# A change to a kernel

A Trainium2 kernel in Tile for eight cores. Each change is traced through the code before it is run; then its result is given, and at the end why.

## The inputs

From the reference program:

~~~python
D_MODEL = 1024
BATCH = 1
SEQ = 256
DEPTH = 2
CTX_LEN = 256
GRID_W = 64
N_MIXERS = 2
N_HGRN = (DEPTH + 1) // 2
N_MAMBA = DEPTH // 2
EPS = 1e-6
HG_HEADS = 8
HG_KDIM = 128
HG_VDIM = D_MODEL // HG_HEADS
HG_KEY = HG_HEADS * HG_KDIM
HG_CHUNK = 16
HG_IN = 3 * HG_KEY + 2 * D_MODEL
HG_SPLITS = [HG_KEY, HG_KEY + D_MODEL, 2 * HG_KEY + D_MODEL, 3 * HG_KEY + D_MODEL]
MB_EXPAND = 2
MB_INNER = MB_EXPAND * D_MODEL
MB_HEADDIM = 64
MB_HEADS = MB_INNER // MB_HEADDIM
MB_GROUPS = 8
MB_HPG = MB_HEADS // MB_GROUPS
MB_STATE = 128
MB_GN = MB_GROUPS * MB_STATE
MB_CONV = 3
MB_CONV_CH = MB_INNER + 2 * MB_GN
MB_CHUNK = 64
MB_IN = MB_INNER + MB_CONV_CH + 2 * MB_HEADS
D_FF = 2816
kernel_name = 'hybrid_hgrn2_mamba2_prefix_dit'
_drawn_inputs = setup_float32
def setup_float32(seed: int = 0) -> dict:
    key = jax.random.key(0)
    ks = jax.random.split(key, 24)
    nrm = lambda k, shape, s: jax.random.normal(k, shape, jnp.float32) * s
    D = D_MODEL
    dt0 = jnp.exp(jax.random.uniform(ks[15], (N_MAMBA, 2, MB_HEADS), jnp.float32)
                  * (math.log(0.1) - math.log(0.001)) + math.log(0.001))
    return {
        'x': nrm(ks[0], (BATCH, SEQ, D), 1.0),
        'c': nrm(ks[1], (BATCH, D), 1.0),
        'ctx': nrm(ks[2], (BATCH, CTX_LEN, D), 1.0),
        'c_ctx': nrm(ks[3], (D,), 1.0),
        'ada_w': nrm(ks[4], (DEPTH, D, 6 * D), D ** -0.5),
        'ada_b': nrm(ks[5], (DEPTH, 6 * D), 0.02),
        'pre_norm': 1.0 + nrm(ks[6], (DEPTH, 2, D), 0.05),
        'post_norm': 1.0 + nrm(ks[7], (DEPTH, 2, D), 0.05),
        'hg_w_in': nrm(ks[8], (N_HGRN, D, HG_IN), D ** -0.5),
        'hg_w_out': nrm(ks[9], (N_HGRN, D, D), D ** -0.5),
        'hg_norm': 1.0 + nrm(ks[10], (N_HGRN, D), 0.05),
        'hg_lb_logits': nrm(ks[11], (2, N_HGRN + 1, HG_KEY), 0.5),
        'mb_w_in': nrm(ks[12], (N_MAMBA, D, MB_IN), D ** -0.5),
        'mb_conv_w': nrm(ks[13], (N_MAMBA, MB_CONV, MB_CONV_CH), MB_CONV ** -0.5),
        'mb_conv_b': nrm(ks[14], (N_MAMBA, MB_CONV_CH), 0.02),
        'mb_dt_bias': dt0 + jnp.log(-jnp.expm1(-dt0)),
        'mb_a_log': jnp.log(jax.random.uniform(ks[16], (N_MAMBA, 2, MB_HEADS), jnp.float32, 1.0, 16.0)),
        'mb_d': 1.0 + nrm(ks[17], (N_MAMBA, MB_HEADS), 0.1),
        'mb_norm': 1.0 + nrm(ks[18], (N_MAMBA, MB_INNER), 0.05),
        'mb_w_out': nrm(ks[19], (N_MAMBA, MB_INNER, D), MB_INNER ** -0.5),
        'ffn_w_up': nrm(ks[20], (DEPTH, D, 2 * D_FF), D ** -0.5),
        'ffn_conv_w': nrm(ks[21], (DEPTH, 3, 3, D_FF), 1.0 / 3.0),
        'ffn_conv_b': nrm(ks[22], (DEPTH, D_FF), 0.02),
        'ffn_w_down': nrm(ks[23], (DEPTH, D_FF, D), D_FF ** -0.5),
    }
def setup_float32(seed=0):
    import zlib
    import numpy as np
    out = dict(_drawn_inputs(seed))
    spreads = {}
    factors = {'mb_conv_b': 6.017, 'mb_d': 19.395, 'ffn_conv_b': 5.205}
    for name, (base, spread) in spreads.items():
        noise = np.random.default_rng([zlib.crc32(name.encode()), seed]).standard_normal(out[name].shape)
        drawn = base * np.exp(spread * noise) if base else spread * noise
        out[name] = jnp.asarray(drawn.astype(out[name].dtype))
    for name, factor in factors.items():
        out[name] = (out[name] * factor).astype(out[name].dtype)
    return out
def setup_inputs():
    return {k: jnp.asarray(v).astype(jnp.bfloat16) for k, v in setup_float32(0).items()}
~~~

## The kernel

This version passes the check below. Parts that the changes do not touch are left out, as marked.

~~~python
import ml_dtypes
import numpy as np
import concourse.bass as bass
from concourse import mybir
BF = mybir.dt.bfloat16
F32 = mybir.dt.float32
U8 = mybir.dt.uint8
AF = mybir.ActivationFunctionType
OP = mybir.AluOpType
ALL = ("core_a", "core_b", "hbm")
EPS = 1e-6
GROUPS = [list(range(8))]
def input_shard_spec():
    return {
        "c": (None, ALL),
        "c_ctx": (ALL,),
        "ada_w": (None, ALL, None),
        "hg_norm": (None, ALL),
        "hg_lb_logits": (None, None, ALL),
        "ffn_conv_w": (None, None, None, ALL),
        "ffn_conv_b": (None, ALL),
        "mb_norm": (None, ALL),
        "mb_d": (None, ALL),
        "mb_dt_bias": (None, None, ALL),
        "mb_a_log": (None, None, ALL),
    }
def _constants():
# ... lines 28 to 69 left out
def kernel(tc, ins, outs):
    from contextlib import ExitStack
    E = mybir.EngineType
    with ExitStack() as ctx:
        ctx.enter_context(tc.manual_schedule(engines={E.Activation, E.Pool, E.SP, E.PE, E.DVE}))
        _kernel(ctx, tc, ins, outs)
def _kernel(ctx, tc, ins, outs):
    from contextlib import ExitStack
    nc = tc.nc
    V, S, PE, G, SY = nc.vector, nc.scalar, nc.tensor, nc.gpsimd, nc.sync
# ... lines 80 to 82 left out
    def new_phase(name):
        phase[0].close()
        phase[0] = ExitStack()
        phase[1] = phase[0].enter_context(tc.sbuf_pool(name=name, bufs=1, reuse_waits="tile"))
    pp = ctx.enter_context(tc.psum_pool(name="pp", bufs=8))
    ncount = [0]
    def W(shape, dt, tag, name=None):
        ncount[0] += 1
        return wp.tile(shape, dt, name=name or f"{tag}_{ncount[0]}", tag=tag)
    def A(shape, dt, tag, bufs=None):
        ncount[0] += 1
        return phase[1].tile(shape, dt, name=f"{tag}_{ncount[0]}", tag=tag, bufs=bufs)
    def P(name, dt=F32, shape=None):
        ncount[0] += 1
        return pp.tile(shape or ([128, 512] if dt == F32 else [128, 1024]), dt, name=f"ps_{name}_{ncount[0]}", tag="ps")
    def mm(out, lhsT, rhs, start=True, stop=True, skip=False):
        return PE.matmul(out, lhsT=lhsT, rhs=rhs, start=start, stop=stop, skip_group_check=skip)
    def bc(apv, n):
        return apv.unsqueeze(len(apv.shape)).to_broadcast([*apv.shape, n])
    new_phase("phA")
    T_EXP, T_SILU, T_SIG = "natural_log_exp_and_others", "silu_and_others", "sigmoid_and_others"
# ... lines 104 to 115 left out
    K = lambda n: cst[:, off[n][0]:off[n][0] + off[n][1]]
# ... lines 117 to 121 left out
    hgw = W([128, 8, 5, 128], BF, "w12")
    hgs = ins["hg_w_in"][0].rearrange("(k p) (s h c) -> s p k h c", p=128, s=5, h=8)
    xown = A([64, 1024], BF, "xown")
    msk = W([128, 256], U8, "msk")
    hd = W([128, 20], BF, "hd")
    S.dma_start(out=pc1[:, 0:1], in_=ins["c"].rearrange("o p -> p o"))
    SY.dma_start(out=adaw[:, 0, 0:2048], in_=ins["ada_w"][0, :, 0:2048])
    SY.dma_start(out=cst[:, 0:256], in_=cbf_d[:, 0:256])
    S.dma_start(out=pc1[:, 1:2], in_=ins["c_ctx"].rearrange("(p o) -> p o", o=1))
    SY.dma_start(out=xnat[:, 2:4, :], in_=ins["ctx"][0].rearrange("(i p) c -> p i c", p=128))
    SY.dma_start(out=xnat[:, 0:2, :], in_=ins["x"][0].rearrange("(i p) c -> p i c", p=128))
    S.preload_act_table_set(T_SILU)
    G.dma_start(out=p1[32:128, :], in_=row(ins["ada_b"][:]))
    G.dma_start(out=p1[0:32, :], in_=row(ins["pre_norm"][:]))
    G.dma_start(out=p2[0:1, :], in_=ins["hg_norm"][:, :])
    G.dma_start(out=p2[1:5, :], in_=ins["hg_lb_logits"].rearrange("d i c -> (d i) c"))
    G.dma_start(out=p2[65:97, :], in_=row(ins["post_norm"][:]))
    pid = SY.partition_id()
    def load_hgw(si):
        SY.dma_start(out=hgw[:, :, si, :], in_=hgs[si][:, :, bass.ds(pid, 1), :].rearrange("p k h c -> p k (h c)"))
    V.memset(scr[:, 2], 0.0)
    att = A([128, 2, 4, 128], BF, "att")
# ... lines 144 to 151 left out
    V.memset(epst[:, 1:2], 1.0)
    upv = ins["ffn_w_up"].rearrange("l (k p) (h c) -> l h p k c", p=128, h=2)
    dnv = ins["ffn_w_down"].rearrange("l (r c) n -> l r c n", r=8)
    mbv = ins["mb_w_in"][0].rearrange("(k p) c -> p k c", p=128)
    mbov = ins["mb_w_out"][0].rearrange("(r p) c -> p r c", p=128)
    def pace(after):
        SY.dma_start(out=pcs[:, 0:after.shape[-1]], in_=after)
    def load_up(l, up, h):
        SY.dma_start(out=up[:, :, h, :], in_=upv[l, h][:, :, bass.ds(pid * 352, 352)])
    def load_da(da, l, mt, a, b):
        SY.dma_start(out=da[:, mt, a:b], in_=dnv[l, a:b, mt * 128:mt * 128 + 128, :].rearrange("r p n -> p r n"))
    def load_db(db, l, a, b):
        SY.dma_start(out=db[:, a:b], in_=dnv[l, a:b, 256:352, :].rearrange("r p n -> p r n"))
    def load_mbw(mbw, o, n, src):
        SY.dma_start(out=mbw[:, :, o:o + n], in_=mbv[:, :, bass.ds(src, n)])
    MA = 32
    MC = (0, MA, 96, 192)
    modp = [W([128, 8, b - a], F32, f"modp{a}") for a, b in zip(MC, MC[1:])]
    mods = W([128, 192], F32, "mods")
    NPX = ((0, 1), (1, 3), (3, 5), (5, 8))
# ... lines 172 to 175 left out
    def hpk(st, k):
        i = next(i for i, (a, b) in enumerate(NPX) if a <= k < b)
        return hps[st][i][:, :, k - NPX[i][0], :]
# ... lines 179 to 187 left out
    def gather(dst, src, pat="R p f -> S p R f"):
        sem = sems.pop()
        i = cc.remote_dma_broadcast_einops(dst, src, remote_sem=sem, repeat=pat)
        cc.wait_inc(sem, i, acquire=[dst])
    def a2a(dst, src, pat="R p S f -> S p R f"):
        sem = sems.pop()
        i = cc.remote_dma_broadcast_einops(dst, src, remote_sem=sem, rearrange=pat)
        cc.wait_inc(sem, i, acquire=[dst])
    def warm(n, cols=512):
        pw = P("warm")
        for _ in range(n):
            mm(pw[:, 0:cols], zer[:], cst[:, 0:cols])
# ... lines 200 to 203 left out
    def ada(part):
        c0, c1 = MC[part:part + 2]
        pa = P("ada")
        for j in range(c0 // 2, c1 // 2):
            o = j * 2 - c0
            mm(pa[:, o:o + 2], adaw[:, j // 48, (j % 48) * 128:(j % 48) * 128 + 128], sct[:])
        return pa
    def ada_take(part, pa):
        c0, c1 = MC[part:part + 2]
        if part == 0:
            tp1 = P("tp1", BF)
            PE.transpose(tp1[:, 0:128], p1[:, :], ident)
            V.tensor_copy(p1T[:], tp1[:, 0:128])
        mo = A([128, c1 - c0], F32, f"mo{part}")
        V.scalar_tensor_tensor(mo[:].rearrange("p (j s) -> p j s", s=2), bc(p1T[:, 32 + c0 // 2:32 + c1 // 2], 2), 0.125,
                               pa[:, 0:c1 - c0].rearrange("p (j s) -> p j s", s=2), OP.mult, OP.add)
        return mo
    def ada_sum(part):
        V.tensor_reduce(mods[:, MC[part]:MC[part + 1]], modp[part][:].rearrange("p r c -> p c r"),
                        mybir.AxisListType.X, OP.add)
# ... lines 224 to 241 left out
    SY.dma_start(out=msk[:], in_=cmask_d[:])
    load_hgw(1)
    SY.dma_start(out=xown[0:32, :], in_=ins["x"][0, bass.ds(pid * 32, 32), :])
    SY.dma_start(out=xown[32:64, :], in_=ins["ctx"][0, bass.ds(pid * 32, 32), :])
    load_hgw(4)
    def load_fconv(mt):
        w = wd3[mt]
        SY.dma_start(out=p2[5 + mt * 18:5 + mt * 18 + 18, 0:w],
                     in_=ins["ffn_conv_w"][:, :, :, mt * 128:mt * 128 + w].rearrange("l a b c -> (l a b) c"))
        SY.dma_start(out=p2[59 + mt * 2:61 + mt * 2, 0:w], in_=ins["ffn_conv_b"][:, mt * 128:mt * 128 + w])
    load_fconv(0)
    SY.dma_start(out=cst[:, 256:], in_=cbf_d[:, 256:])
    load_fconv(1)
    SY.dma_start(out=adaw[:, 0, 2048:], in_=ins["ada_w"][0, :, 2048:])
    load_fconv(2)
    mbdt = W([128, 8, 2, 32], BF, "mbdt")
    mcw, mcb = ins["mb_conv_w"][0], ins["mb_conv_b"]
    SY.dma_start(out=adaw[:, 1], in_=ins["ada_w"][1])
    hgo = W([128, 8, 1024], BF, "w16")
    SY.dma_start(out=hgo[:], in_=ins["hg_w_out"][0].rearrange("(r p) c -> p r c", p=128))
    up0 = W([128, 8, 2, 352], BF, "up")
    load_up(0, up0, 0)
# ... lines 264 to 269 left out
    def fold(l, i):
        V.scalar_tensor_tensor(am[l][i][:], modv[l][:, 3 * i + 1], 1.0, bc(pre[:, l, i], 2), OP.add, OP.mult)
    def fold_more(l, i):
        V.tensor_tensor(gm[l][i][:], modv[l][:, 3 * i + 2], bc(post[:, l, i], 2), OP.mult)
        if (l, i) != (0, 0):
            V.tensor_copy(shb[l][i][:], sh(l, i))
# ... lines 276 to 290 left out
    def fproj(d, k):
        mm(fps[d][:], hgw[:, k, 2 + d, :], hT[:, k, :], k == 0, k == 7)
# ... lines 293 to 319 left out
    def proj(p_, si, ks):
        for k in ks:
            mm(p_[:], hgw[:, k, si, :], hT[:, k, :], k == 0, k == 7)
# ... lines 323 to 338 left out
    def kgate(d):
        V.tensor_scalar(kT[:, d], sg[:, d], lbt[:, 4 + d:5 + d], lbt[:, 2 + d:3 + d], OP.mult, OP.add)
# ... lines 341 to 343 left out
    def vproj(tiles):
        for i in tiles:
            for k in range(8):
                mm(vp[:, i * 128:i * 128 + 128], hT[:, k, i * 128:i * 128 + 128], hgw[:, k, 1, :], k == 0, k == 7)
    lfT = A([128, 2, 4, 128], BF, "lfT")
    def lf_t(d):
        tpl = P("lfT", BF)
        for i in range(4):
            PE.transpose(tpl[:, i * 128:i * 128 + 128], lf[:, d, i * 128:i * 128 + 128], ident)
        V.tensor_copy(lfT[:, d].rearrange("p i t -> p (i t)"), tpl[:, 0:512])
# ... lines 354 to 361 left out
    EX = A([128, 2, 4, 16], F32, "EX")
    EXb = A([128, 2, 4, 16], BF, "EXb")
    EP = [A([128, 512], BF, f"EP{d}") for d in range(2)]
    EN = [A([128, 512], BF, f"EN{d}") for d in range(2)]
    KB = scr[:, 2].rearrange("p (d i j s) -> p d i j s", d=2, i=4, j=4)
# ... lines 367 to 370 left out
    def blocks(d, o, n):
        v = KB[:, d].rearrange("p i j s -> p i (j s)")[:, :, o:o + (n - 1) * 160 + 32]
        return bass.AP(v.tensor, v.offset, [list(v.ap[0]), list(v.ap[1]), [160, n], [1, 32]])
    def decayed(eng, d, dl, c0):
        n = 4 - dl
        sc_ = bc(EXb[:, d, :, c0:c0 + n], 32)
        if d == 0:
            eng.tensor_tensor(blocks(d, dl * 128, n), blocks(d, 0, n), sc_, OP.mult)
        else:
            eng.tensor_tensor(blocks(d, dl * 32, n), blocks(d, dl * 160, n), sc_, OP.mult)
    def khT_(d):
        tpk = P("khT", BF)
        for i in range(4):
            PE.transpose(tpk[:, i * 128:i * 128 + 128], kh[:, d, i * 128:i * 128 + 128], ident)
        S.copy(khT[:, d].rearrange("p i t -> p (i t)"), tpk[:, 0:512])
    for d in range(2):
# ... lines 387 to 400 left out
        V.tensor_tensor(kh[:, d].rearrange("p (i j s) -> p i j s", i=4, j=4), blocks(d, 0, 4),
                        bc(EXb[:, d, :, 10:14], 32), OP.mult)
        decayed(G, d, 3, 5)
        decayed(G, d, 2, 3)
# ... lines 405 to 407 left out
    for d in range(2):
        V.tensor_tensor(qc[:, d].rearrange("p i j s -> p (i j s)"), qs[:], EP[d][:], OP.mult)
        G.tensor_tensor(qh[:, d], qc[:, d], bc(EXb[:, d, :, 6:10], 32), OP.mult)
        decayed(V, d, 1, 0)
    gp = P("g")
# ... lines 413 to 453 left out
    for d in range(2):
        V.copy_predicated(att[:, d], msk[:, d * 128:d * 128 + 128].unsqueeze(1).to_broadcast([128, 4, 128]),
                          pts[d][:].rearrange("p (i t) -> p i t", i=4))
        V.scalar_tensor_tensor(s3[d][:], s2f[d][:], EX[:, d, scan[d][2], 14:15], pus[d][:, 256:384], OP.mult, OP.add)
# ... lines 458 to 496 left out
    load_up(0, up0, 1)
    load_da(da0, 0, 1, 0, 6)
    warm(6)
    HD = 6
    def out_tiles(name, tok):
        t = [P(name) for _ in range(2)]
        at = lambda d: t[d >= HD][:, (d - (d >= HD) * HD) * tok:(d - (d >= HD) * HD) * tok + tok]
        views = [(x[:, 0:(b - a) * tok].rearrange("p (d t) -> p d t", t=tok), a, b)
                 for x, a, b in zip(t, (0, HD), (HD, 8))]
        return at, views
    at, py = out_tiles("y", 64)
    for d in range(8):
        for r in range(8):
            mm(at(d), hgo[:, r, d * 128:d * 128 + 128], rg[:, r, :], r == 0, r == 7)
    idb = lambda n: ident.unsqueeze(1).to_broadcast([128, n, 128])
    def dgo(mt, t):
        return t if mt == 1 else (9 + t if mt == 2 else 15 + t)
    def conv_diag(l, part, dgf):
        for mt, t0, t1 in (((1, 0, 9), (2, 3, 6) if l == 0 else (2, 0, 9)), ((0, 3, 6),))[part]:
            b0, o = 5 + mt * 18 + l * 9, dgo(mt, t0)
            G.tensor_tensor(dgf[:, o:o + t1 - t0], idb(t1 - t0), bc(p2T[:, b0 + t0:b0 + t1], 128), OP.mult)
        return dgf
    def rstd_of(src, nd, tok, scale, tag, dt=F32):
        pm = P("ms")
        for d in range(nd):
            mm(pm[:, 0:tok], ones, src[:, d, :], d == 0, d == nd - 1)
        r_ = A([128, tok], F32, tag, bufs=2)
        r = r_ if dt == F32 else A([128, tok], dt, tag + "b", bufs=2)
        S.activation(r_[:], pm[:, 0:tok], AF.Ln, bias=epst[:, 0:1], scale=scale)
        S.activation(r[:], r_[:], AF.Exp, scale=-0.5)
        return r
    sent = {}
    def post_norm(views, tok, ns, gmv):
        v4 = lambda t: t.rearrange("p d (s t) -> p d s t", s=ns)
        sq = A([128, 8, tok], BF, f"nsq{tok}")
        p1_ = A([128, 8, tok], BF, f"np{tok}")
        for yv, a, b in views:
            S.activation(sq[:, a:b], yv, AF.Square)
            V.tensor_tensor(v4(p1_[:, a:b]), v4(yv), bc(gmv[:, a:b, 0:ns], tok // ns), OP.mult)
        return p1_, rstd_of(sq, 8, tok, 1.0 / 1024, "r1", BF)
    def norm_stage(views, tok, ns, gmv, amv, st, fill=None):
        n2 = tok // ns
        v4 = lambda t: t.rearrange("p d (s t) -> p d s t", s=ns)
        warm(1)
        p1_, r = post_norm(views, tok, ns, gmv)
        if fill:
            warm(2)
            fill[0]()
        warm(5 if fill else 8)
        sq2 = A([128, 8, tok], BF, f"nsq2{tok}")
        p2_ = A([128, 8, tok], F32, f"npb{tok}")
        parts = ((V, 0, 3), (V, 3, 6), (G, 6, 8))
        for eng, a, b in parts:
            eng.tensor_tensor(p1_[:, a:b], p1_[:, a:b], r[:].unsqueeze(1).to_broadcast([128, b - a, tok]), OP.mult)
        for eng, a, b in parts:
            eng.tensor_tensor(xres[:, a:b, 0:tok], xres[:, a:b, 0:tok], p1_[:, a:b], OP.add)
        V.tensor_tensor(sq2[:, 3:6], xres[:, 3:6, 0:tok], xres[:, 3:6, 0:tok], OP.mult)
        for a, b in ((0, 3), (6, 8)):
            S.activation(sq2[:, a:b], xres[:, a:b, 0:tok], AF.Square)
        for eng, a, b in parts:
            eng.tensor_tensor(v4(p2_[:, a:b]), v4(xres[:, a:b, 0:tok]), bc(amv[:, a:b, 0:ns], n2), OP.mult)
        r2 = rstd_of(sq2, 8, tok, 1.0 / 1024, "r2")
        if len(fill or ()) > 2:
            fill[2]()
        warm(9)
        for i, (a, b) in enumerate(NPX):
            hsend = A([128, b - a, tok], BF, f"hs{tok}{i}")
            V.tensor_tensor(hsend[:], p2_[:, a:b], r2[:].unsqueeze(1).to_broadcast([128, b - a, tok]), OP.mult)
            sent["h"] = hsend[0:1, b - a - 1, 0:32]
            gather(hps[st][i][:].rearrange("p r d t -> p r (d t)"), hsend[:].rearrange("p d t -> p (d t)"))
        return fill[1]() if fill else None
    def up_bias(l, up):
        box = []
        def gemv():
            pb = P("ub")
            for h in range(2):
                for mt in range(3):
                    w, c = wd3[mt], (h * 3 + mt) * 2
                    for k in range(8):
                        mm(pb[0:w, c:c + 2], up[:, k, h, mt * 128:mt * 128 + w], shb[l][1][:, k, :], k == 0, k == 7)
            box.append(pb)
        def take():
            pb = box[0]
            ub = W([128, 6, 2], F32, "ub")
            h2 = lambda t: t.rearrange("p (h c) -> p h c", h=2)
            ubf = ub[:].rearrange("p c s -> p (c s)")
            V.tensor_copy(h2(ubf)[:, :, 0:4], h2(pb[:, 0:12])[:, :, 0:4])
            V.tensor_copy(h2(ubf)[0:96, :, 4:6], h2(pb[0:96, 0:12])[:, :, 4:6])
            return ub
        return gemv, take
    def ffn(l, up, dn, st, dgf, ub):
        S.preload_act_table_set(T_SILU)
        ns = 2 if l == 0 else 1
        tok = 32 * ns
        N = 8 * tok
        hv = lambda k: hpk(st, k).rearrange("p r (s t) -> p s r t", s=ns)
        vw = lambda ps: ps[:, 0:N].rearrange("p (s r t) -> p s r t", s=ns, r=8)
        pa = [P("a") for _ in range(3)]
        for k in range(8):
            for mt in range(3):
                w = wd3[mt]
                mm(vw(pa[mt])[0:w], up[:, k, 0, mt * 128:mt * 128 + w], hv(k), k == 0, k == 7)
        for mt in range(3):
            w = wd3[mt]
            S.activation(apx[mt][0:w, 1:5, 1:65], pa[mt][0:w, 0:256].rearrange("p (a b) -> p a b", a=4), AF.Identity,
                         bias=ub[0:w, mt, 0:1])
            if ns == 2:
                S.activation(apc[mt][0:w, 1:257], pa[mt][0:w, 256:512], AF.Identity, bias=ub[0:w, mt, 1:2])
        da, db = dn
        order = (1, 0, 2) if ns == 2 else (1, 2, 0)
        accs = {}
        def tap(eng, mt, t):
            w = wd3[mt]
            if t == 0:
                accs[mt] = A([128, 256], F32, f"acc{mt}")
            src = apx[mt][0:w, t // 3:t // 3 + 4, t % 3:t % 3 + 64]
            b = 5 + mt * 18 + l * 9 + t
            o, wt = accs[mt][0:w].rearrange("p (a b) -> p a b", a=4), p2T[0:w, b:b + 1]
            if t == 0:
                eng.tensor_scalar(o, src, wt, None, OP.mult)
            else:
                eng.scalar_tensor_tensor(o, src, wt, o, OP.mult, OP.add)
        if ns == 2:
            seq = [(0, 0), (0, 1), (0, 2)] + [x for t in range(6) for x in ((0, t + 3), (2, t))] + [(2, t) for t in (6, 7, 8)]
            cuts = (0, 11, 16, 18)
        else:
            seq = [(0, t) for t in range(9)]
            cuts = (0, 6, 9, 9)
        def taps(n):
            for mt, t in seq[cuts[n]:cuts[n + 1]]:
                tap(V, mt, t)
        taps(0)
        pvs, pcs_ = {}, {}
        def vproj_(mt):
            w = wd3[mt]
            pvs[mt] = P("v")
            for k in range(8):
                mm(vw(pvs[mt])[0:w], up[:, k, 1, mt * 128:mt * 128 + w], hv(k), k == 0, k == 7)
        def conv(mt):
            w = wd3[mt]
            if mt or ns == 2:
                pcs_[mt] = P("cv")
            if mt == 1 or (mt == 2 and ns == 1):
                for t in range(9):
                    mm(pcs_[mt][0:w, 0:256].rearrange("p (a b) -> p a b", a=4), dgf[0:w, dgo(mt, t), 0:w],
                       apx[mt][0:w, t // 3:t // 3 + 4, t % 3:t % 3 + 64], t == 0, t == 8)
            if ns == 2:
                for t in range(3):
                    mm(pcs_[mt][0:w, 256:512], dgf[0:w, dgo(mt, 3 + t), 0:w], apc[mt][0:w, t:t + 256], t == 0, t == 2)
        def send(mt):
            w = wd3[mt]
            sv = A([128, 512], F32, "sv", bufs=2)
            cb_ = p2T[0:w, 59 + mt * 2 + l:60 + mt * 2 + l]
            if mt in accs:
                S.activation(sv[0:w, 0:256], accs[mt][0:w], AF.Silu, bias=cb_)
                if ns == 2:
                    S.activation(sv[0:w, 256:512], pcs_[mt][0:w, 256:512], AF.Silu, bias=cb_)
            else:
                S.activation(sv[0:w, 0:N], pcs_[mt][0:w, 0:N], AF.Silu, bias=cb_)
            snd = A([w, 8, tok], BF, f"snd{mt}{tok}")
            for s in range(ns):
                V.scalar_tensor_tensor(snd[:, :, s * 32:s * 32 + 32], vw(pvs[mt])[0:w, s], ub[0:w, 3 + mt, s:s + 1],
                                       vw(sv)[0:w, s], OP.add, OP.mult)
            sent["f"] = snd[0:1, 7, 0:32]
            a2a(rf[l][mt][:], snd[:])
        a, b, c = order
        vproj_(a)
        conv(a)
        conv(b)
        vproj_(b)
        conv(c)
        vproj_(c)
        send(a)
        if l == 0:
            pace(sent["f"])
            load_db(db, 0, 3, 6)
        taps(1)
        send(b)
        if l == 0:
            pace(sent["f"])
            load_db(db, 0, 6, 8)
        taps(2)
        send(c)
        S.preload_act_table_set(T_EXP)
        at, py = out_tiles("yf", tok)
        for yv, d0, d1 in py:
            mm(yv, zer[:], cst[:, 0:(d1 - d0) * tok], True, False, True)
        for mt in order:
            last = mt == order[2]
            for r, d in [(r, d) for d in range(8) for r in range(8)] if last else [(r, d) for r in range(8) for d in range(8)]:
                wt = da[:, mt, r, d * 128:d * 128 + 128] if mt < 2 else db[:, r, d * 128:d * 128 + 128]
                mm(at(d), wt, rf[l][mt][:, r, :], False, last and r == 7, True)
        return py
    dgf0 = conv_diag(0, 0, W([128, 21, 128], BF, "dgf"))
    new_phase("phB")
    ub0 = norm_stage(py, 64, 2, gm[0][0], am[0][1], 0, up_bias(0, up0))
    conv_diag(0, 1, dgf0)
    ada_sum(2)
    for i in range(2):
        fold(1, i)
        fold_more(1, i)
    pace(sent["h"])
    load_da(da0, 0, 1, 6, 8)
    load_da(da0, 0, 0, 0, 4)
    load_da(da0, 0, 0, 4, 8)
    db0 = W([96, 8, 1024], BF, "w16")
    load_db(db0, 0, 0, 3)
    mbw = W([128, 8, 768], BF, "w12")
    p3T = W([128, 18], F32, "p3T")
    dgm = W([128, 4, 3, 128], BF, "dgm")
    wdt = W([128, 8, 8], BF, "wdt")
    dI = W([128, 4, 128], BF, "dI")
    mb = W([128, 6, 2], F32, "mb")
    pidv = V.partition_id()
    py = ffn(0, up0, (da0, db0), 0, dgf0, ub0)
    pace(sent["f"])
    SY.dma_start(out=mbdt[:], in_=mbv[:, :, 6144:6208].rearrange("p k (d h) -> p k d h", d=2))
    V.tensor_copy(wdt[:].rearrange("p k (d j) -> p k d j", d=2), mbdt[:, :, :, bass.ds(pidv * 4, 4)])
    load_mbw(mbw, 256, 128, pid * 128 + 4096)
    load_mbw(mbw, 384, 128, pid * 128 + 5120)
    load_mbw(mbw, 0, 256, pid * 256 + 2048)
    SY.dma_start(out=p3[0:6, :], in_=mcw[:, bass.ds(pid * 256, 256)].rearrange("t (a c) -> a t c", a=2))
    SY.dma_start(out=p3[12:14, :], in_=mcb[:, bass.ds(pid * 256, 256)].rearrange("o (a c) -> (o a) c", a=2))
    for ct in range(2, 4):
        o = pid * 128 + ct * 1024
        SY.dma_start(out=p3[ct * 3:ct * 3 + 3, :], in_=mcw[:, bass.ds(o, 128)])
        SY.dma_start(out=p3[12 + ct:13 + ct, :], in_=mcb[:, bass.ds(o, 128)])
    SY.dma_start(out=p3[16:18, :], in_=row(ins["mb_norm"][:]))
    SY.dma_start(out=hd[:, 0:8], in_=ins["mb_dt_bias"].rearrange("o d j -> o (d j)").to_broadcast([128, 8]))
    SY.dma_start(out=hd[:, 8:16], in_=ins["mb_a_log"].rearrange("o d j -> o (d j)").to_broadcast([128, 8]))
    SY.dma_start(out=hd[:, 16:20], in_=ins["mb_d"][:].to_broadcast([128, 4]))
    load_mbw(mbw, 512, 256, pid * 256)
    mbo = W([128, 16, 1024], BF, "mbo")
    def load_mbo(q):
        SY.dma_start(out=mbo[:, 4 * q:4 * q + 4], in_=mbov[:, 4 * q:4 * q + 4])
    box = []
    def mb_gemv():
        pdt = P("dt")
        mm(pdt[:, 0:32], zer[:], cst[:, 0:32], True, False, True)
        for i in range(4):
            for k in range(8):
                mm(pdt[:, i * 8:i * 8 + 8], shb[1][0][:, k, i // 2:i // 2 + 1].to_broadcast([128, 128]), wdt[:, k],
                   False, False, True)
        box.append(pdt)
    def mb_gemv2():
        pb = P("mb")
        for ct in range(4):
            for k in range(8):
                mm(pb[:, ct * 2:ct * 2 + 2], mbw[:, k, ct * 128:ct * 128 + 128], shb[1][0][:, k, :], k == 0, k == 7)
        tp3 = P("tp3", BF)
        PE.transpose(tp3[:, 0:18], p3[:, :], ident[0:18, 0:18])
        box.extend((pb, tp3))
    def mb_take():
        V.tensor_copy(p3T[:], box[2][:, 0:18])
        V.tensor_copy(mb[:, 0:4].rearrange("p c s -> p (c s)"), box[1][:, 0:8])
    norm_stage(py, 64, 2, gm[0][1], am[1][0], 1, (mb_gemv, mb_take, mb_gemv2))
    G.tensor_tensor(dgm[:].rearrange("p a b c -> p (a b) c"), idb(12), bc(p3T[:, 0:12], 128), OP.mult)
    G.tensor_tensor(dI[:], idb(4), bc(hd[:, 16:20], 128), OP.mult)
    dgf1 = conv_diag(1, 0, W([128, 21, 128], BF, "dgf"))
    new_phase("phC")
    pace(sent["h"])
    for q in range(4):
        load_mbo(q)
    up1 = W([128, 8, 2, 352], BF, "up")
    for h in range(2):
        load_up(1, up1, h)
    da1 = W([128, 2, 8, 1024], BF, "big32")
    for a in (0, 4):
        load_da(da1, 1, 1, a, a + 4)
    load_da(da1, 1, 0, 0, 2)
    hv = lambda k: hpk(1, k).rearrange("p r (s t) -> p s r t", s=2)
    pdt = box[0]
    pps = {ct: P("mp") for ct in (2, 3)}
    def mproj(ct, ks=range(8)):
        n, ns = (512, 2) if ct < 3 else (256, 1)
        for k in ks:
            mm(pps[ct][:, 0:n].rearrange("p (s r t) -> p s r t", s=ns, r=8), mbw[:, k, ct * 128:ct * 128 + 128],
               hv(k)[:, 0:ns], k == 0, k == 7)
    hc = [A([128, 2, 2, 256], BF, f"hc{i}") for i in range(4)]
    for k in range(8):
        if k % 2 == 0:
            for kk in range(2):
                V.tensor_copy(hc[k // 2][:, kk].rearrange("p s (r t) -> p s r t", r=8), hv(k + kk))
        for i in range(4):
            mm(pdt[:, i * 8:i * 8 + 8], hc[k // 2][:, k % 2, i // 2, (i % 2) * 128:(i % 2) * 128 + 128], wdt[:, k],
               False, k == 7, True)
        if k % 2:
            mproj(2, (k - 1, k))
            mproj(3, (k - 1, k))
    def mpad(eng, ct):
        for s in range(2 if ct < 3 else 1):
            o, x_, b_ = mpd[ct][:, s, 1:257], pps[ct][:, s * 256:s * 256 + 256], mb[:, ct, s:s + 1]
            if eng is S:
                S.activation(o, x_, AF.Identity, bias=b_)
            else:
                V.tensor_scalar(o, x_, b_, None, OP.add)
    cvs = {}
    def mconv(ct):
        n, ns = (512, 2) if ct < 3 else (256, 1)
        pc = P("mc")
        for t in range(3):
            mm(pc[:, 0:n].rearrange("p (s t) -> p s t", s=ns), dgm[:, ct, t, :], mpd[ct][:, 0:ns, t:t + 256], t == 0, t == 2)
        cv = A([128, 512], BF, f"cv{ct}")
        cvs[ct] = (cv, pc, n)
    def msilu(ct):
        cv, pc, n = cvs[ct]
        S.activation(cv[:, 0:n], pc[:, 0:n], AF.Silu, bias=p3T[:, 12 + ct:13 + ct])
    dtr = A([128, 4, 8], F32, "dtr")
    dtb = A([128, 4, 8], F32, "dtb")
    dta = A([128, 4, 8], BF, "dta")
    dt = A([128, 4, 8], F32, "dt")
    av = A([128, 8], F32, "av")
    b4 = lambda x: x.unsqueeze(1).to_broadcast([128, 4, 8])
    S.activation(av[:], hd[:, 8:16], AF.Exp)
    V.tensor_tensor(dtr[:], pdt[:, 0:32].rearrange("p (i c) -> p i c", i=4), b4(hd[:, 0:8]), OP.add)
    S.activation(dtb[:], dtr[:], AF.Abs)
    S.activation(dtb[:], dtb[:], AF.Exp, scale=-1.0)
    S.activation(dtb[:], dtb[:], AF.Ln, bias=epst[:, 1:2])
    V.scalar_tensor_tensor(dt[:], dtr[:], 0.0, dtb[:], OP.max, OP.add)
    V.scalar_tensor_tensor(dta[:], dt[:], -1.0, b4(av[:]), OP.mult, OP.mult)
    ldt = A([128, 2, 8], F32, "ldt")
    V.tensor_scalar(ldt[:], dt[:, 0:2], 1e-37, None, OP.max)
    S.activation(ldt[:], ldt[:], AF.Ln)
    mpad(V, 2)
    mpad(V, 3)
    pps[0] = P("mp")
    mproj(0)
    pbz = P("mbz")
    for i in range(2):
        for k in range(8):
            mm(pbz[:, i:i + 1], mbw[:, k, 512 + i * 128:640 + i * 128], shb[1][0][:, k, 0:1], k == 0, k == 7)
    V.tensor_copy(mb[:, 4:6, 0], pbz[:, 0:2])
    psm = P("sm")
    le, ge, sgt, slt = K("f0")[:, 0:128], K("b0")[:, 256:384], K("sgt"), K("slt")
    for d in range(2):
        tri = le if d == 0 else ge
        strict = sgt if d == 0 else slt
        first = d
        o = d * 4
        c = lambda i: dta[:, i, o:o + 4]
        q = lambda n: psm[:, n * 8 + o:n * 8 + o + 4]
        mm(q(first), tri, c(first))
        mm(q(1 - first), ones, c(first), True, False)
        mm(q(1 - first), tri, c(1 - first), False, True)
        mm(q(2 + 1 - first), strict, c(2 + 1 - first))
        mm(q(2 + first), ones, c(2 + 1 - first), True, False)
        mm(q(2 + first), strict, c(2 + first), False, True)
    nacs = A([128, 2, 8], F32, "nacs")
    V.tensor_tensor(nacs[:].rearrange("p i c -> p (i c)"), ldt[:].rearrange("p i c -> p (i c)"), psm[:, 0:16], OP.subtract)
    wf = A([128, 2, 8], BF, "wf")
    wfe = A([128, 16], F32, "wfe")
    S.activation(wfe[:], psm[:, 16:32], AF.Exp)
    Wt, Cd, pes = {}, {}, {}
    for jp in range(2):
        for d in range(2):
            e = A([128, 2, 384], BF, f"Wt{jp}{d}")
            ec = A([128, 2, 256], BF, f"Cd{jp}{d}")
            for jj in range(2):
                Wt[2 * jp + jj, d], Cd[2 * jp + jj, d] = e[:, jj], ec[:, jj]
            pes[jp, d] = (e, ec)
    col = lambda i, c: dta[:, i, c:c + 1].to_broadcast([128, 128])
    f0, b0 = K("f0"), K("b0")
    def clamped_sums(d):
        pe_ = P("ac")
        for jj in range(2):
            c, o = d * 4 + jj, jj * 256
            mm(pe_[:, o:o + 256], col(d, c), (b0 if d else f0)[:, 128:384], True, False, True)
            h = o if d else o + 128
            mm(pe_[:, h:h + 128], col(1 - d, c), ge if d else le, False, True, True)
        S.activation(pes[0, d][1][:].rearrange("p j t -> p (j t)"), pe_[:], AF.Exp)
        X = A([128, 2, 384], F32, "X", bufs=2)
        for jj in range(2):
            c, o = d * 4 + jj, jj * 256
            for i, x0, t0, w in (((0, 0, 0, 128), (1, 128, 0, 256)) if d else ((0, 0, 0, 256), (1, 256, 128, 128))):
                V.tensor_scalar(X[:, jj, x0:x0 + w], pe_[:, o + t0:o + t0 + w], nacs[:, i, c:c + 1], ldt[:, i, c:c + 1],
                                OP.add, OP.min)
        return X
    def masked(j, d):
        c = d * 4 + j
        pe_ = P("ac")
        mm(pe_[:], col(d, c), b0 if d else f0, True, False, True)
        if d:
            mm(pe_[:, 0:256], col(0, c), b0[:, 256:512], False, False, True)
        else:
            mm(pe_[:, 256:512], col(1, c), f0[:, 0:256], False, False, True)
        for b in (0, 2):
            mm(pe_[:, b * 128:b * 128 + 128], ident, K("negb") if d else K("negf"), False, True, True)
        bl = pe_[:].rearrange("p (b t) -> p b t", b=4)
        e = Wt[j, d].rearrange("p (b t) -> p b t", b=3)
        for o, x_, i in ((e[:, 0], bl[:, 0], 0), (e[:, 1:3], bl[:, 1:3], 1)) if d else ((e[:, 0:2], bl[:, 0:4:3], 0),
                                                                                     (e[:, 2], bl[:, 2], 1)):
            S.activation(o, x_, AF.Exp, bias=nacs[:, i, c:c + 1])
        S.activation(Cd[j, d].rearrange("p (b t) -> p b t", b=2), bl[:, 1:4:2], AF.Exp)
    X0 = clamped_sums(0)
    X1 = clamped_sums(1)
    mpad(V, 0)
    V.tensor_tensor(wf[:].rearrange("p i c -> p (i c)"), wfe[:], dt[:, 2:4].rearrange("p i c -> p (i c)"), OP.mult)
    masked(2, 0)
    mconv(2)
    masked(2, 1)
    mconv(3)
    S.activation(pes[0, 0][0][:], X0[:], AF.Exp)
    masked(3, 0)
    S.activation(pes[0, 1][0][:], X1[:], AF.Exp)
    masked(3, 1)
    S.preload_act_table_set(T_SILU)
    pps[1] = P("mp")
    mproj(1)
    mpad(V, 1)
    mconv(0)
    msilu(2)
    msilu(3)
    msilu(0)
    Bt, Ct = cvs[2][0], cvs[3][0]
    zp = P("z")
    def zproj(i):
        for k in range(8):
            mm(zp[:, i * 256:i * 256 + 256].rearrange("p (r t) -> p r t", r=8), mbw[:, k, 512 + i * 128:640 + i * 128],
               hv(k)[:, 0], k == 0, k == 7)
    zproj(0)
    mconv(1)
    msilu(1)
    pcb = P("cb")
    mm(pcb[:, 0:256], Bt[:, 0:128], Ct[:, 0:256])
    mm(pcb[:, 256:512], Bt[:, 128:256], Ct[:, 0:256])
    zproj(1)
    def wmul(j, d):
        V.tensor_tensor(Wt[j, d], Wt[j, d], cbm[d][:].rearrange("p i t -> p (i t)"), OP.mult)
    def cmul(eng, j, d):
        eng.tensor_tensor(Cd[j, d], Cd[j, d], Ct[:, 0:256], OP.mult)
    jd = [(j, d) for j in range(4) for d in range(2)]
    for j, d in jd:
        cmul(V if d == 0 else G, j, d)
    cbm = [A([128, 3, 128], BF, f"cbm{d}") for d in range(2)]
    pcv = pcb[:].rearrange("p (b t) -> p b t", b=4)
    for d in range(2):
        V.tensor_tensor(cbm[d][:, 0:3:2], pcv[:, 0:4:3], (ge if d else le).unsqueeze(1).to_broadcast([128, 2, 128]), OP.mult)
        V.tensor_copy(cbm[d][:, 1], pcv[:, 1 + d])
    tpb = P("bT", BF)
    for i in range(2):
        PE.transpose(tpb[:, i * 128:i * 128 + 128], Bt[:, 256 + i * 128:256 + i * 128 + 128], ident)
    Bc = A([128, 2, 128], BF, "Bc")
    S.copy(Bc[:].rearrange("p i c -> p (i c)"), tpb[:, 0:256])
    zs = A([128, 2, 256], BF, "zs")
    for j in range(2):
        for d in range(2):
            wmul(j, d)
    xs = A([128, 2, 2, 256], BF, "hc0")[:].rearrange("p a s c -> p (a s) c")
    tpx2 = [P("xsT", BF) for _ in range(2)]
    for h in (1, 0):
        for c_ in range(2):
            for i in (2 * h, 2 * h + 1):
                PE.transpose(tpx2[h][:, (i % 2) * 256 + c_ * 128:(i % 2) * 256 + c_ * 128 + 128],
                             cvs[c_][0][:, i * 128:i * 128 + 128], ident)
    for i in range(2):
        S.activation(zs[:, i], zp[:, i * 256:i * 256 + 256], AF.Silu, bias=mb[:, 4 + i, 0:1])
    S.preload_act_table_set(T_EXP)
    xsw = [A([128, 2, 4, 64], BF, f"xsw{d}") for d in range(2)]
    for h in (1, 0):
        V.tensor_copy(xs[:, 2 * h:2 * h + 2].rearrange("p i c -> p (i c)"), tpx2[h][:, 0:512])
        if h:
            for d in range(2):
                (V, G)[d].tensor_tensor(xsw[d][:], xs[:, 2:4].rearrange("p i (j c) -> p i j c", j=4),
                                        bc(wf[:, :, d * 4:d * 4 + 4], 64), OP.mult)
    for j in (2, 3):
        for d in range(2):
            wmul(j, d)
    warm(6)
    pst = P("st")
    for d in range(2):
        for i in range(2):
            mm(pst[:, d * 256:d * 256 + 256], Bc[:, i, :], xsw[d][:, i].rearrange("p j c -> p (j c)"), i == 0, i == 1)
    Sd = A([128, 2, 256], BF, "Sd")
    S.copy(Sd[:].rearrange("p d c -> p (d c)"), pst[:])
    yz = A([128, 2, 384], F32, "X", bufs=2)[:, :, 0:256]
    ysq = A([128, 2, 256], BF, "ysq")
    for i in range(2):
        pyt = P("yt")
        for j in (2 * i, 2 * i + 1):
            o0 = (j % 2) * 64
            o = pyt[o0:o0 + 64, 0:256]
            t0, t1 = pyt[o0:o0 + 64, 0:128], pyt[o0:o0 + 64, 128:256]
            xj = lambda s_: xs[:, s_, j * 64:j * 64 + 64]
            mm(o, xj(0), Wt[j, 0][:, 0:256], True, False, True)
            mm(o, xj(1), Wt[j, 1][:, 128:384], False, False, True)
            mm(t1, xj(1), Wt[j, 0][:, 256:384], False, False, True)
            mm(t0, xj(0), Wt[j, 1][:, 0:128], False, False, True)
            mm(t0, xj(0), dI[:, j], False, False, True)
            mm(t1, xj(1), dI[:, j], False, False, True)
            for d in range(2):
                mm(o, Sd[:, d, j * 64:j * 64 + 64], Cd[j, d], False, d == 1, True)
        V.tensor_tensor(yz[:, i], pyt[:, 0:256], zs[:, i], OP.mult)
        S.activation(ysq[:, i], yz[:, i], AF.Square)
    ry = rstd_of(ysq, 2, 256, 1.0 / 256, "ry")
    sm_ = A([128, 8, 2, 32], BF, "sm_")
    for i in range(2):
        V.scalar_tensor_tensor(sm_[:, :, i, :], yz[:, i].rearrange("p (r t) -> p r t", r=8), p3T[:, 16 + i:17 + i],
                               ry[:].rearrange("p (r t) -> p r t", r=8), OP.mult, OP.mult)
    a2a(rm[:].rearrange("p r i t -> p r (i t)"), sm_[:].rearrange("p r i t -> p r (i t)"))
    pace(sm_[0:1, 7, 1, :])
    db1 = W([96, 8, 1024], BF, "w16")
    for q in range(2):
        load_db(db1, 1, 4 * q, 4 * q + 4)
    load_da(da1, 1, 0, 2, 4)
    ubx1 = up_bias(1, up1)
    ubx1[0]()
    ub1 = ubx1[1]()
    warm(8)
    at, py = out_tiles("ym", 32)
    for d in range(8):
        for k in range(16):
            mm(at(d), mbo[:, k, d * 128:d * 128 + 128], rm[:, k // 2, k % 2, :], k == 0, k == 15)
    new_phase("phD")
    norm_stage(py, 32, 1, gm[1][0], am[1][1], 2)
    pace(sent["h"])
    load_da(da1, 1, 0, 4, 8)
    py = ffn(1, up1, (da1, db1), 2, dgf1, ub1)
    p1_, r = post_norm(py, 32, 1, gm[1][1])
    xb = A([128, 8, 32], BF, "xb")
    fs = A([128, 256], BF, "fs")
    ov = outs[0][0].rearrange("(r t) (q c) -> q t r c", r=8, q=4)
    for h in range(2):
        a, b, pq = 4 * h, 4 * h + 4, slice(64 * h, 64 * h + 64)
        V.tensor_tensor(p1_[:, a:b], p1_[:, a:b], r[:].unsqueeze(1).to_broadcast([128, 4, 32]), OP.mult)
        V.tensor_tensor(xb[:, a:b], xres[:, a:b, 0:32], p1_[:, a:b], OP.add)
        pf = P("fin", BF)
        for d in range(a, b):
            q = d // 2
            PE.transpose(pf[q * 32:q * 32 + 32, (d % 2) * 128:(d % 2) * 128 + 128], xb[:, d, :], ident)
        (S.copy if h == 0 else V.tensor_copy)(fs[pq], pf[pq, 0:256])
        gather(rfin[pq], fs[pq])
    for h in range(2):
        for q in (2 * h, 2 * h + 1):
            (SY, S)[q % 2].dma_start(out=ov[q], in_=rfin[q * 32:q * 32 + 32])
~~~

## The check

Each version is built for the chip and then run in the instruction-level simulator with its race detector on. The run must end, and the outputs must be finite and agree with the reference within bounds. A version can fail by a data race, a semaphore race, a deadlock, NaN or inf, wrong values, a read of memory that it has not written, or a refusal by the build. The simulator fills memory that was never written with NaN and refuses most reads of bytes that still belong to an earlier tile. Tile gives a tile its slot at its first write; tiles of one tag take their slots in the order in which the code first writes them, while other ready work may be reordered; a deadlock over slots is found when the kernel is built.

## Change 1, to the kernel above

~~~diff
--- before.py
+++ after.py
@@ -722,10 +722,6 @@
         SY.dma_start(out=p3[ct * 3:ct * 3 + 3, :], in_=mcw[:, bass.ds(o, 128)])
         SY.dma_start(out=p3[12 + ct:13 + ct, :], in_=mcb[:, bass.ds(o, 128)])
     SY.dma_start(out=p3[16:18, :], in_=row(ins["mb_norm"][:]))
-    SY.dma_start(out=hd[:, 0:8], in_=ins["mb_dt_bias"].rearrange("o d j -> o (d j)").to_broadcast([128, 8]))
-    SY.dma_start(out=hd[:, 8:16], in_=ins["mb_a_log"].rearrange("o d j -> o (d j)").to_broadcast([128, 8]))
-    SY.dma_start(out=hd[:, 16:20], in_=ins["mb_d"][:].to_broadcast([128, 4]))
-    load_mbw(mbw, 512, 256, pid * 256)
     mbo = W([128, 16, 1024], BF, "mbo")
     def load_mbo(q):
         SY.dma_start(out=mbo[:, 4 * q:4 * q + 4], in_=mbov[:, 4 * q:4 * q + 4])
@@ -751,10 +747,14 @@
         V.tensor_copy(mb[:, 0:4].rearrange("p c s -> p (c s)"), box[1][:, 0:8])
     norm_stage(py, 64, 2, gm[0][1], am[1][0], 1, (mb_gemv, mb_take, mb_gemv2))
     G.tensor_tensor(dgm[:].rearrange("p a b c -> p (a b) c"), idb(12), bc(p3T[:, 0:12], 128), OP.mult)
-    G.tensor_tensor(dI[:], idb(4), bc(hd[:, 16:20], 128), OP.mult)
     dgf1 = conv_diag(1, 0, W([128, 21, 128], BF, "dgf"))
     new_phase("phC")
     pace(sent["h"])
+    SY.dma_start(out=hd[:, 0:8], in_=ins["mb_dt_bias"].rearrange("o d j -> o (d j)").to_broadcast([128, 8]))
+    SY.dma_start(out=hd[:, 8:16], in_=ins["mb_a_log"].rearrange("o d j -> o (d j)").to_broadcast([128, 8]))
+    SY.dma_start(out=hd[:, 16:20], in_=ins["mb_d"][:].to_broadcast([128, 4]))
+    G.tensor_tensor(dI[:], idb(4), bc(hd[:, 16:20], 128), OP.mult)
+    load_mbw(mbw, 512, 256, pid * 256)
     for q in range(4):
         load_mbo(q)
     up1 = W([128, 8, 2, 352], BF, "up")
@@ -763,7 +763,6 @@
     da1 = W([128, 2, 8, 1024], BF, "big32")
     for a in (0, 4):
         load_da(da1, 1, 1, a, a + 4)
-    load_da(da1, 1, 0, 0, 2)
     hv = lambda k: hpk(1, k).rearrange("p r (s t) -> p s r t", s=2)
     pdt = box[0]
     pps = {ct: P("mp") for ct in (2, 3)}
@@ -997,7 +996,7 @@
     db1 = W([96, 8, 1024], BF, "w16")
     for q in range(2):
         load_db(db1, 1, 4 * q, 4 * q + 4)
-    load_da(da1, 1, 0, 2, 4)
+    load_da(da1, 1, 0, 0, 3)
     ubx1 = up_bias(1, up1)
     ubx1[0]()
     ub1 = ubx1[1]()
@@ -1009,7 +1008,7 @@
     new_phase("phD")
     norm_stage(py, 32, 1, gm[1][0], am[1][1], 2)
     pace(sent["h"])
-    load_da(da1, 1, 0, 4, 8)
+    load_da(da1, 1, 0, 3, 8)
     py = ffn(1, up1, (da1, db1), 2, dgf1, ub1)
     p1_, r = post_norm(py, 32, 1, gm[1][1])
     xb = A([128, 8, 32], BF, "xb")
~~~

### Trace

1. Hunks in order.
 - Hunk 1: removes from the stretch before the second norm stage three SY loads of `hd` (columns 0:8, 8:16, 16:20) and `load_mbw(mbw, 512, 256, pid * 256)`.
 - Hunk 2: drops the Pool product into `dI` before `new_phase("phC")`; re-adds the `hd` loads, the `dI` product and the `mbw` load after `pace(sent["h"])`.
 - Hunk 3: drops `load_da(da1, 1, 0, 0, 2)` in phase C.
 - Hunk 4: rows 2:4 of `da1` mt 0 become rows 0:3.
 - Hunk 5: rows 4:8 become rows 3:8.
 No PSUM bank, shape of a tile, tag or explicit semaphore is altered.

2. Does anything read `hd` between the old and the new place? The removed lines stood before `mbo = W(...)`. Between there and the new place come `mb_gemv` (reads `zer`, `cst`, `shb[1][0]`, `wdt`), `mb_gemv2` (`mbw`, `shb`, `p3`), `mb_take`, `norm_stage`, the `dgm` product (`p3T`), and `conv_diag(1, 0, ...)` (`p2T`). None names `hd`. The printed readers are `G.tensor_tensor(dI[:], ...)`, `S.activation(av[:], hd[:, 8:16], AF.Exp)` and `b4(hd[:, 0:8])`, all later in program order than the new loads. The 20 columns are covered: 8 + 8 + 4.

3. Does any reader of `mbw` columns 512:768 come too early? `mb_gemv2` runs inside `norm_stage` as `fill[2]()`, with ct 0..3: ct = 0 reads 0:128, ct = 3 reads 384:512. Column 512 is never reached. `mproj` uses ct 2, 3, then 0, 1: at most 512. Readers of 512 and above are `pbz` (`512 + i * 128:640 + i * 128`, so 512:640 and 640:768) and `zproj`, both after the moved load. Slot: the tag "w12" passes from `hgw` to `mbw` at the first write, `load_mbw(mbw, 256, 128, ...)`, which stays where it was. No later printed tile of that tag exists.

4. Who reads `dI` and when? Only `mm(t0, xj(0), dI[:, j], ...)` and its t1 twin, far below the new Pool write. `dI` is a W tile, not from the phase pool, so closing phB does not touch it; the same holds for `hd` (`W([128, 20], BF, "hd")`) and `mbw`. The product is Pool, SBUF to SBUF, with a broadcast operand as before: legal.

5. Can the order create a cycle? Pool now stops at `dI` until the third `hd` load lands. That load sits on SY behind `pace(sent["h"])`, which reads the last `hsend` of the second norm stage. That tile is written by V from `p2_` and `r2`; Pool's share of `p2_` (d 6:8) precedes `dgm`, `dgf1` and `dI` on Pool's queue. SY ahead of it holds mixer loads and `p3`, needing no later Pool work. So the chain V → SY → Pool closes without a return edge. Pool's next printed work is `cmul(G, j, 1)`, later by program order. The sends of that norm stage also precede `dI`.

6. Do the SY loads behind the moved ones wait on something that waits for them? `load_mbo`, `up1` (needs `up0` released, read last in ffn 0), `da1` (needs `da0`, read in ffn 0's down product). Those readers do not need `hd`. The Activation queue waits for `hd[:, 8:16]` at `av`, after norm-stage work; nothing in the SY prefix needs `av`.

7. It was ordered behind nothing but the slot. PE reads through `pbz` follow a tracked write. The skill says two DMAs of one queue are not ordered in completion; the new reads depend on dependency semaphores made by Tile, not on queue position.

8. `da1` rows of mt 0: first load 0:3, second 3:8. Union is 0..7, each once. mt 1 has 0:4 and 4:8. The down product reads `da[:, mt, r, ...]` for mt 0, 1 and r 0..7, in `ffn(1, ...)` after both loads. The first write of `da1` (tag "big32") is still the mt 1 load, so slot order is unchanged. `load_da` with a run of 3 or 5: `dnv[l, a:b, ...]` to `da[:, mt, a:b]`, both [128, b-a, 128]; shapes match. The disjoint rows need no mutual ordering.

9. Is removing the phase C load taking away a wait? It followed two other `da1` loads that already carry the slot wait. `pace(sm_[0:1, 7, 1, :])` then orders 0:3 behind `sm_`; rows 3:8 stand behind the norm-stage pace of phase D. Neither feeds `norm_stage(..., 2)`, so no cycle.

10. Allocation of `wp`, `hd` and `pcs` lines is partly left out; the printed readers decide the moves. No fault was found. The riskiest new access is Pool's read of `hd[:, 16:20]` for `dI`, straight after its load, closed by the `hd` load line printed just above it and the tracked dependency. A pass is forecast.

Verdict before the run: it passes the check (chance of passing: 91 in 100).

### Result

The version passed the check.

## Why change 1 passed

A near version read memory that it had not written, or went out of bounds:

~~~text
concourse.bass_interp.WorkerFailure: Worker process crashed during simulation: 1 (exit code 1), 2 (exit code 1), 3 (exit code 1), 4 (exit code 1), 5 (exit code 1), 6 (exit code 1), 7 (exit code 1), 8 (exit code 1)
Worker 1 raised RuntimeError: Attempt to read data for sbuf tensor hd_12_117 (id: 17) accessed memory that's uninitialized
(The other workers' errors are in this exception's `raised`, and on stderr.)
~~~

From that version to this one:

~~~diff
--- before.py
+++ after.py
@@ -748,5 +748,4 @@
     norm_stage(py, 64, 2, gm[0][1], am[1][0], 1, (mb_gemv, mb_take, mb_gemv2))
     G.tensor_tensor(dgm[:].rearrange("p a b c -> p (a b) c"), idb(12), bc(p3T[:, 0:12], 128), OP.mult)
-    G.tensor_tensor(dI[:], idb(4), bc(hd[:, 16:20], 128), OP.mult)
     dgf1 = conv_diag(1, 0, W([128, 21, 128], BF, "dgf"))
     new_phase("phC")
@@ -755,4 +754,5 @@
     SY.dma_start(out=hd[:, 8:16], in_=ins["mb_a_log"].rearrange("o d j -> o (d j)").to_broadcast([128, 8]))
     SY.dma_start(out=hd[:, 16:20], in_=ins["mb_d"][:].to_broadcast([128, 4]))
+    G.tensor_tensor(dI[:], idb(4), bc(hd[:, 16:20], 128), OP.mult)
     load_mbw(mbw, 512, 256, pid * 256)
     for q in range(4):
~~~

The easiest place to break was the Pool product into `dI`. It reads `hd[:, 16:20]`, and change 1 moves the only printed writer of those columns, the `mb_d` load, from before the second norm stage to after `pace(sent["h"])`. The version is right because `G.tensor_tensor(dI[:], idb(4), bc(hd[:, 16:20], 128), OP.mult)` moved too and now stands after that load. A read gets its wait from a write that the code has already issued, so Tile makes Pool wait for the DMA.

The near version left the product before `new_phase("phC")`, ahead of the loads. There was then no earlier write to wait on, and the simulator stopped with "Attempt to read data for sbuf tensor hd_12_117 ... uninitialized". That is the one line by which the two versions differ, so the message names the buffer and the diff names the reader.

The other moved data hold as well. `av` and `dtr` read `hd` further down in phase C. Columns 512 to 767 of `mbw` are first read by `pbz` and then `zproj`. Rows 0:3 and 3:8 of `da1` mt 0 are both issued before `ffn(1, ...)`.

The rule comes from the code's order of write and read, confirmed by the message.

The trace in hindsight. The forecast was right. Step 2 decided it, with step 10: every reader of `hd`, the `dI` product included, follows the new loads. Step 10 also named the access at which the near version failed. Recounted: `hd` 8 + 8 + 4 = 20 columns; `mb_gemv2` stops at column 512; `da1` mt 0 rows 3 + 5 = 8, mt 1 rows 4 + 4.

One figure in step 8 is false: `da[:, mt, a:b]` and its source are [128, b-a, 1024], not [128, b-a, 128], since `da1` is `W([128, 2, 8, 1024], BF, "big32")` and the load keeps all of `n`; the two sides still match, so the step's conclusion stands. Step 7 is also wrong that the old `mbw` load was ordered behind nothing but the slot: it stood on SY after `pace(sent["f"])`. Neither error touches the verdict.

Step 10 notes that the allocation of `wp` and `pcs` is left out; the verdict does not rest on it. The pass settles, for the build and the simulator, the doubts in steps 5, 6 and 9 about a cycle through SY, Pool and Activation. It says nothing of a run on the chip.

To carry over. To carry over: when a load is moved later in a Tile kernel, list every reader of the rows or columns that it writes and check that each stands after the new place in the code, since a read placed before its only write has nothing to wait on.
